# A change to a kernel

A Trainium2 kernel in Tile. Each change is traced through the code before it is run; then its result is given, and at the end why.

## The inputs

From the reference program:

~~~python
D_MODEL = 1024
BATCH = 1
SEQ = 256
DEPTH = 4
N_MIXERS = 3
HEAD_DIM = 64
RMS_EPS = 1e-6
SWA_Q_HEADS = D_MODEL // HEAD_DIM
SWA_KV_HEADS = SWA_Q_HEADS // 4
SWA_WINDOW = 128
ROPE_THETA = 150000.0
GLA_HEADS = 4
GLA_DK = D_MODEL // 2
GLA_DV = D_MODEL
GLA_RANK = 16
GLA_TAU = 16.0
GLA_CHUNK = 64
FOX_HEADS = D_MODEL // HEAD_DIM
FOX_BLOCK = 128
D_FF = -(-8 * D_MODEL // (3 * 256)) * 256
DEPTH_2 = 1
MIX_WIDTH = D_MODEL
WIDTH_A = MIX_WIDTH // 2
WIDTH_B = MIX_WIDTH - WIDTH_A
N_HEADS_A = WIDTH_A // HEAD_DIM
DIFF_V_DIM = 2 * HEAD_DIM
N_HEADS_B = WIDTH_B // DIFF_V_DIM
DILATED_PATTERNS = ((128, 1), (512, 4), (2048, 16))
D_FF_2 = 2816
CONV_WIDTH = 3
NUM_BUCKETS = 32
MAX_DISTANCE = 2048
N_BIAS_HEADS = N_HEADS_A + N_HEADS_B
Q_BLOCK = 128
EPS = 1e-6
NEG = -1e30
PROJ_WIDTH = 3 * WIDTH_A + 2 * N_HEADS_B * 2 * HEAD_DIM + WIDTH_B
_drawn_inputs = setup_inputs
def setup_inputs(seed=0):
    out = dict(first_inputs(seed))
    for name, value in second_inputs(seed + 1).items():
        if name != "x":
            out[name + "_2"] = value
    return out
def setup_inputs(seed=0):
    import zlib
    import numpy as np
    out = dict(_drawn_inputs(seed))
    spreads = {}
    factors = {'swa_sinks': 8.0,
     'gla_b_gate': 5.493,
     'gla_head_norm': 4.97,
     'q_norm_a_2': 8.0,
     'k_norm_a_2': 8.0,
     'q_norm_b_2': 6.807,
     'k_norm_b_2': 6.977,
     'lambda_q1_2': 3.159,
     'lambda_k1_2': 2.955,
     'lambda_q2_2': 16.102,
     'lambda_k2_2': 13.156,
     'conv_b_2': 5.098}
    for name, (base, spread) in spreads.items():
        noise = np.random.default_rng([zlib.crc32(name.encode()), seed]).standard_normal(out[name].shape)
        drawn = base * np.exp(spread * noise) if base else spread * noise
        out[name] = __import__('jax').numpy.asarray(drawn.astype(out[name].dtype))
    for name, factor in factors.items():
        out[name] = (out[name] * factor).astype(out[name].dtype)
    return out
~~~

## The kernel

This version passes the check below. Parts that the changes do not touch are left out, as marked.

~~~python
import math
from collections import deque
from contextlib import ExitStack
import numpy as np
import concourse.bass as bass
import concourse.tile as tile
from concourse import mybir
from concourse.bass import ds, ts
from concourse.masks import make_identity
from concourse._compat import with_exitstack
F32 = mybir.dt.float32
F32R = mybir.dt.float32r
# ... lines 13 to 15 left out
AF = mybir.ActivationFunctionType
ALU = mybir.AluOpType
AX = mybir.AxisListType
PSUM = bass.MemoryType.PSUM
# ... lines 20 to 25 stand in the diff
NF = FF // P
EPS = 1e-6
NEG = -1e30
LAMBDA_INIT = 0.8 - 0.6 * math.exp(-0.3 * 0)
NO_SYNC = mybir.DependencyInfo(mybir.DependencyClass.NoSync, mybir.DependencyReason.DATA)
EXP_FUNCS = (AF.Exp, AF.Ln)
SILU_FUNCS = (AF.Silu,)
PK, PN = 4, 256
CW = 2 * PK * PN
HEADS_IN_FLIGHT = 6
class Chunk:
    def __init__(self, src, a, b):
        self.src, self.a, self.b = src, a, b
        self.raw = None
        self.pieces = [Piece(self, k, min(a, k + PK)) for k in range(0, a, PK)]
class Piece:
    def __init__(self, chunk, k0, k1):
        self.chunk, self.k0, self.k1 = chunk, k0, k1
        self.users, self.hi, self.lo = 0, None, None
    def __call__(self, k, c=slice(None)):
        return self.hi[:, k - self.k0, c], self.lo[:, k - self.k0, c]
class AdaChunk:
    def __init__(self, src):
        self.src, self.users, self.raw = src, 0, None
class Head:
    def __init__(self, gen, ready=lambda: True, pre=None):
        self.gen, self.ready, self.pre = gen, ready, pre
@with_exitstack
def kernel_body(ctx: ExitStack, tc: tile.TileContext, I: dict, out: bass.AP, stop: int = 99):
    nc = tc.nc
    PE, ACT, DVE, POOL = nc.tensor, nc.scalar, nc.vector, nc.gpsimd
    N_RAW, N_PIECE, N_ADA = 3, 4, 3
    const = ctx.enter_context(tc.tile_pool(name="const", bufs=1))
    wraw = ctx.enter_context(tc.tile_pool(name="wraw", bufs=N_RAW))
    whi = ctx.enter_context(tc.tile_pool(name="whi", bufs=N_PIECE))
    wlo = ctx.enter_context(tc.tile_pool(name="wlo", bufs=N_PIECE))
    araw = ctx.enter_context(tc.tile_pool(name="araw", bufs=N_ADA))
    slab = ctx.enter_context(tc.tile_pool(name="slab", bufs=6))
    tmp = ctx.enter_context(tc.tile_pool(name="tmp", bufs=2))
# ... lines 65 to 67 left out
    uid = [0]
    def nm(s):
        uid[0] += 1
        return f"{s}_{uid[0]}"
# ... lines 72 to 78 stand in the diff
        return tm(list(shape), dtype, "k1")
    def sl_tile(shape, dtype, name):
        return slab.tile(shape, dtype, tag="slab", name=nm(name))
    table = [None]
    def act(out_, in_, func, **kw):
        cls = "exp" if func in EXP_FUNCS else "silu" if func in SILU_FUNCS else None
        if cls is not None and table[0] != cls:
            ACT.preload_act_table_set("natural_log_exp_and_others" if cls == "exp" else "silu_and_others")
            table[0] = cls
        return ACT.activation(out_, in_, func, **kw)
    units = []
    sides = []
    lane, lane_on = deque(), []
    def unit(fn, pieces=(), pump=True):
        for p in pieces:
            p.users += 1
        units.append((fn, list(pieces), pump))
    def spawn(gen):
        try:
            next(gen)
            sides.append(gen)
        except StopIteration:
            pass
    def advance(gens):
        for g in list(gens):
            try:
                next(g)
            except StopIteration:
                gens.remove(g)
# ... lines 108 to 121 left out
    def flush_sides():
        while sides:
            advance(sides)
# ... lines 125 to 131 left out
    def pump(splitting=True, weights=10 ** 6):
        moved = True
        while moved:
            moved = False
            raw_live[:] = [c for c in raw_live if any(q.hi is None for q in c.pieces)]
            if loads and len(raw_live) < N_RAW and n_loaded[0] < weights:
                n_loaded[0] += 1
                c = loads.popleft()
                c.raw = wraw.tile([P, c.a, c.b], F32, tag="raw", name=nm("raw"))
# ... lines 141 to 144 left out
            if ada_loads and len(ada_live) < N_ADA:
                c = ada_loads.popleft()
                c.raw = araw.tile([P, CW], F32, tag="ar", name=nm("ar"))
# ... lines 148 to 151 left out
            if splitting and splits and splits[0].chunk.raw is not None and len(piece_live) < N_PIECE:
                q = splits.popleft()
                n = q.k1 - q.k0
                q.hi = whi.tile([P, n, q.chunk.b], F32R, tag="hi", name=nm("hi"))
                q.lo = wlo.tile([P, n, q.chunk.b], F32R, tag="lo", name=nm("lo"))
# ... lines 157 to 163 left out
        for _, pieces, _ in units:
# ... lines 165 to 175 left out
        for fn, pieces, pmp in units:
# ... lines 177 to 187 left out
    ones = const.tile([P, P], F32, tag="ones", name="ones")
# ... lines 189 to 230 left out
    def pcol(name, k=0):
        c0 = col[name] + k
        return pT[:, c0:c0 + 1]
    def pcols(name, n, k=0):
        c0 = col[name] + k
        return pT[:, c0:c0 + n]
# ... lines 237 to 252 left out
    def turn_rows(t, pr):
        pt = ps("T")
        PE.transpose(pt[:, 0:P], pr, ident)
        DVE.tensor_copy(pT[:, t * P:(t + 1) * P], pt[:, 0:P])
    def mm3(o, st, mv, start, stop_):
        (sh, sl), (mh, ml) = st, mv
        PE.matmul(o, sh, mh, start=start, stop=False)
        PE.matmul(o, sh, ml, start=False, stop=False)
        PE.matmul(o, sl, mh, start=False, stop=stop_)
    def split(src, hi, lo):
        ACT.copy(hi, src)
# ... lines 264 to 270 stand in the diff
        yield
        yield
        pt = ps("T")
        for cb in range(4):
            PE.transpose(pt[:, cb * P:(cb + 1) * P], m[:, cb * P:(cb + 1) * P], ident)
        DVE.tensor_tensor(
            mods[l][:, b * 16:(b + 1) * 16].rearrange("p (g c) -> p g c", g=4),
# ... lines 278 to 281 left out
    def ada(n, pump=True):
        for _ in range(n):
            if not ada_queue:
                return
            l, b, kt = ada_queue.popleft()
            w, cname = ada_src[l]
            ch = AdaChunk(w[kt * P:(kt + 1) * P, b * CW:(b + 1) * CW])
            def emit(l=l, b=b, kt=kt, ch=ch, cname=cname):
                if b == 0 and kt == 0:
# ... lines 291 to 298 stand in the diff
                if kt == KT - 1:
# ... lines 300 to 324 stand in the diff
        DVE.tensor_tensor(r, y, y, op=ALU.mult)
        DVE.scalar_tensor_tensor(m, r, -0.5, m, op0=ALU.mult, op1=ALU.mult)
        DVE.scalar_tensor_tensor(r, m, 1.5, y, op0=ALU.add, op1=ALU.mult)
        return r
    def rstd_wide(ps_sum, n):
        w = ps_sum.shape[-1]
        m, yi, t = k1([P, w]), k1([P, w], I32), k1([P, w])
        DVE.tensor_scalar(m, ps_sum, 1.0 / n, EPS, op0=ALU.mult, op1=ALU.add)
        DVE.tensor_scalar(yi, m.bitcast(I32), 1, None, op0=ALU.arith_shift_right)
        DVE.tensor_scalar(yi, yi, -1.0, float(0x5F3759DF), op0=ALU.mult, op1=ALU.add)
        y = yi.bitcast(F32)
        for _ in range(3):
            DVE.scalar_tensor_tensor(t, y, -0.5, m, op0=ALU.mult, op1=ALU.mult)
# ... lines 338 to 403 stand in the diff
    def group_tm(c, evac):
        accs = {}
        for k, pc in enumerate(c.pieces):
            for tb in range(2):
                def emit(k=k, tb=tb, pc=pc):
                    if k == 0:
                        accs[tb] = ps("acc")
                    a = accs[tb][:, 0:c.b]
                    for kk in range(pc.k0, pc.k1):
                        mm3(a, h(kk, slice(tb * P, (tb + 1) * P)), pc(kk), kk == 0, kk == KT - 1)
# ... lines 414 to 427 stand in the diff
            if k == PK:
                drain()
            return mv(k)
# ... lines 431 to 438 stand in the diff
            accs = {}
            for n, ch in enumerate(src):
                for pc in ch.pieces:
                    for i in range(2):
                        def emit(n=n, pc=pc, i=i, c=c, accs=accs):
                            if n == 0 and pc.k0 == 0:
                                accs[i] = ps("acc")
                            a = accs[i][:, 0:S]
                            for kk in range(pc.k0, pc.k1):
                                g = 8 * n + kk
                                mm3(a, pc(kk, slice(i * P, (i + 1) * P)), av(g), g == 0, g == NF - 1)
                            if g == NF - 1:
                                ev(a, 2 * c + i)
                        unit(emit, [pc], pump=not (c == 3 and pc.k1 == NF % 8 and n == 2))
    def ffn_acts():
        st = {}
        def av(f):
            return st["t"][f // 4][:, 0, f % 4, :], st["t"][f // 4][:, 1, f % 4, :]
        def alloc():
            st["t"] = [sl_tile([P, 2, 4, S], F32R, "act") for _ in range(6)]
        return alloc, av
    def act_out(f, sg, u, av):
        a = tm([P, S], F32, "qr")
# ... lines 462 to 487 stand in the diff
        PE.matmul(s[:, 0:P], identb, causal, start=False, stop=True)
        PE.matmul(s[:, P:3 * P], qa(1), ka(2), start=True, stop=False)
        if mask_prev:
            PE.matmul(s[:, P:3 * P], identb, band, start=False, stop=True)
        else:
            PE.matmul(s[:, 2 * P:3 * P], identb, causal, start=False, stop=True)
        sl = (slice(0, P), slice(P, 3 * P))
# ... lines 495 to 524 left out
        pt = tm([P, 512], F32, "pt")
# ... lines 526 to 541 left out
        o["hi"] = sl_tile([P, KT, S], F32R, "ohi")
        o["lo"] = sl_tile([P, KT, S], F32R, "olo")
    cossin = const.tile([P, 2, S], F32, tag="cossin", name="cossin")
    sinks = const.tile([P, 32], F32, tag="sinks", name="sinks")
    def rope(a, scale, dst):
        rt = k1()
        for r in range(4):
            src = 32 * (r ^ 1)
            act(rt[32 * r:32 * r + 32, :], a[src:src + 32, :], AF.Copy, scale=scale if r % 2 else -scale)
        t1 = k1()
        DVE.scalar_tensor_tensor(t1, a, scale, cossin[:, 0, :], op0=ALU.mult, op1=ALU.mult)
# ... lines 553 to 559 stand in the diff
                st["kk"] = sl_tile([P, 4, S], F32, "kk")
                st["v"] = sl_tile([P, 2, PN], F32, "v")
                o_alloc(o)
            kr = k1()
            yield from rope(a, 1.0, kr)
            yield
            for e in range(2):
                for d in range(2):
                    (DVE.tensor_copy if d else ACT.copy)(
                        st["kk"][64 * d:64 * d + 64, 2 * t + e, :], kr[64 * e:64 * e + 64, :])
            yield
            yield
            done.add(("k", t))
# ... lines 573 to 579 left out
        def heads(g):
            for i in range(2):
                res = {}
                for e in range(2):
                    hd = 4 * g + 2 * i + e
                    sl = slice(64 * e, 64 * e + 64)
                    lane.append(Head(causal_head(
                        res, e,
                        lambda b, sl=sl, i=i: st["q", g][sl, i, b * P:(b + 1) * P],
                        lambda n, sl=sl: st["kk"][sl, g, 0:n * P],
                        True, sinks[:, li * 16 + hd:li * 16 + hd + 1],
                        lambda e, b: st["v"][:, b, g * 64:(g + 1) * 64],
                        lambda i=i: (o["hi"][:, 2 * g + i, :], o["lo"][:, 2 * g + i, :])),
                        lambda i=i: {("q", g, i), ("k", g // 2), "v"} <= done))
        def ev_q(i, a, g):
# ... lines 595 to 607 stand in the diff
        ada(2)
# ... lines 609 to 616 stand in the diff
        m = k1()
        DVE.tensor_scalar(m[0:n], a, bias, 0.0, op0=ALU.add, op1=ALU.min)
        act(ab[0:n], ab[0:n], AF.Exp, scale=-1.0)
        act(ab[0:n], ab[0:n], AF.Ln, bias=ones[0:n, 0:1])
        yield
# ... lines 622 to 640 stand in the diff
            o_alloc(o)
            lf = k1([16, S])
            lc = [tm([16, S], F32, "sq") for _ in range(2)]
            def chain():
                yield from log_sigmoid(lf, narrow_rows(), pT[0:16, col["bf"]:col["bf"] + 1], 16)
                yield
                DVE.tensor_tensor_scan(lc[0], ones[0:16, 0:1].to_broadcast([16, S]), lf, 0.0,
                                       op0=ALU.mult, op1=ALU.add)
                DVE.tensor_scalar_mul(lc[1], lc[0], -1.0)
                st["lc"] = lc
            spawn(chain())
        def qk_alloc(c):
            t = sl_tile([66, 2, 4, S], F32, "qk")
# ... lines 654 to 660 left out
        def ev_qk(e, i, a, c):
            if e == 0 and i == 0:
                qk_alloc(c)
                if c:
                    qk_rows(c)
            t = st["qk", c][e]
            for y in range(2):
                sl = slice(64 * y, 64 * y + 64)
                if e == 0:
                    ACT.activation(t[0:64, 2 * i + y, :], a[sl], AF.Copy, scale=0.125)
                else:
                    DVE.tensor_copy(t[0:64, 2 * i + y, :], a[sl])
            if e == 1 and i == 1:
                heads(c)
        def heads(c):
            for i in range(2):
                res = {}
                for e in range(2):
                    hl = 2 * i + e
                    lane.append(Head(causal_head(
                        res, e,
                        lambda b, hl=hl: st["qk", c][0][:, hl, b * P:(b + 1) * P],
                        lambda n, hl=hl: st["qk", c][1][:, hl, 0:n * P],
                        False, None,
                        lambda e, b, i=i: st["v"][:, b, (4 * c + 2 * i + e) * 64:(4 * c + 2 * i + e + 1) * 64],
                        lambda i=i: (o["hi"][:, 2 * c + i, :], o["lo"][:, 2 * c + i, :])),
                        lambda: {("v", c), ("rows", c)} <= done))
        def ev_v(tb, a, c):
# ... lines 689 to 708 stand in the diff
            st["q"], st["k"] = qk[:, 0], qk[:, 1]
            lb = sl_tile([P, 2, 4, S], F32, "lb")
            st["E"], st["b"] = lb[:, 0], lb[:, 1]
            qke = sl_tile([P, 2, 4, S], F32, "qke")
            st["qe"], st["ke"] = qke[:, 0], qke[:, 1]
            st["at"] = sl_tile([P, 4, 3, P], F32, "at")
            st["v"] = sl_tile([P, 2, D], F32, "v")
            st["sr"] = sl_tile([P, KT, S], F32, "sr")
            for hd in range(4):
                for bl in (0, 2):
# ... lines 719 to 725 stand in the diff
            def chain(hd):
                a = ps("S")
                PE.matmul(a[:, 0:S], wg[:, hd * P:(hd + 1) * P], al, start=True, stop=True)
                yield from log_sigmoid(ls[:, hd, :], a[:, 0:S], pcol("bgate", hd), P)
                for y in range(2):
                    sl = slice(y * P, (y + 1) * P)
                    DVE.tensor_tensor_scan(b[:, hd, sl], ones, ls[:, hd, sl], 0.0, op0=ALU.mult, op1=ALU.add)
# ... lines 733 to 738 left out
        def level_products(li):
            qe, ke = (st["q"], st["k"]) if li == 7 else (st["qe"], st["ke"])
            for hp in range(2):
                a = ps("S")
                for y in range(2):
                    hd = 2 * hp + y
                    for bl in range(2):
                        c0 = (2 * y + bl) * P
# ... lines 747 to 764 left out
            a = ps("S")
# ... lines 766 to 783 left out
        def ev_qk(e, i, a, c):
            if e == 0 and i == 0 and c == 0:
                alloc()
            if e == 0:
                ACT.activation(st["q"][:, 2 * c + i, :], a, AF.Copy, scale=float(np.float32(P ** -0.5)))
            else:
                DVE.tensor_copy(st["k"][:, 2 * c + i, :], a)
            if (e, i, c) == (1, 1, 1):
                st["qk"] = True
        def finish_head(hd):
# ... lines 794 to 801 left out
            sq = tm([P, 2, S], F32, "pt")
            ACT.activation(sq, os_, AF.Square)
            yield
            s2 = ps("S")
# ... lines 806 to 809 left out
            for e in range(2):
                t = tm([P, S], F32, "nt")
                DVE.scalar_tensor_tensor(t, os_[:, e, :], pcol("hnorm", e), r, op0=ALU.mult, op1=ALU.mult)
                t2 = k1()
                DVE.tensor_tensor(t2, t, st["sr"][:, 2 * hd + e, :], op=ALU.mult)
                split(t2, o["hi"][:, 2 * hd + e, :], o["lo"][:, 2 * hd + e, :])
        def start_heads():
            drain()
            act(st["sr"], st["sr"], AF.Silu)
# ... lines 819 to 826 stand in the diff
            group_tm(cols(w_in, D + c * PN),
                     lambda tb, a, c=c: ACT.copy(st["v"][:, tb, c * PN:(c + 1) * PN], a))
            ada(1)
        for c in range(4):
            group([cols(w_in, 2 * D + c * PN)],
# ... lines 832 to 839 stand in the diff
        yield
        vec = tm([12, 512], F32, "pt")
        DVE.tensor_tensor(vec, a[0:12, :], m_lg, op=ALU.add)
        nc.gpsimd.dma_start(bias_d, vec)
    def toeplitz(res, key, hd):
# ... lines 845 to 855 left out
        DVE.reduce_sum(ld, lp, axis=AX.X)
# ... lines 857 to 863 left out
        s = ps("S")
# ... lines 865 to 870 left out
        DVE.reduce_max(mx, p, axis=AX.X)
# ... lines 872 to 881 left out
    def transpose_full(p):
        t = ps("T")
        for kb in range(2):
            for n, qb in enumerate((1, 0)):
                PE.transpose(t[:, kb * S + qb * P:kb * S + (qb + 1) * P], p[:, n, kb * P:(kb + 1) * P], ident)
# ... lines 887 to 893 stand in the diff
            st["v"] = [v[:, 0], v[:, 1]]
            o_alloc(o)
            for name in ("q_norm_a_2", "q_norm_b_2"):
                g8[name] = tm([P, 1], F32, "g8" + name, 1)
                DVE.tensor_scalar_mul(g8[name], pcol(name), 0.125)
        def head_norm(a, gcol, dst, key):
            qs = tm([P, S], F32, "qs")
            ACT.copy(qs, a)
            sq = k1()
# ... lines 903 to 910 left out
        def ev_qk(e, i, a, part, c):
            if (part, c, e, i) == (0, 0, 0, 0):
                alloc()
            if e == 0 and i == 0:
                st["qk", part, c] = sl_tile([P, 2, 2, S], F32, "qk")
            sx = "ab"[part]
            gcol = pcol(f"k_norm_{sx}_2") if e else g8[f"q_norm_{sx}_2"]
            spawn(head_norm(a, gcol, st["qk", part, c][:, e, i, :], (part, c, e, i)))
        def ev_v(tb, a, part, c):
# ... lines 920 to 934 left out
        def ops(part, c, i, e):
            sl = slice(64 * e, 64 * e + 64)
            qk = st["qk", part, c]
            return (lambda b: qk[sl, 0, i, b * P:(b + 1) * P]), qk[sl, 1, i, :]
        def head_a(res, e, c, i):
            tp = res.pop(e)
            qa, ka = ops(0, c, i, e)
# ... lines 942 to 958 left out
        def head_b(res, e, c, i):
            hd = 2 * c + i
            qa, ka = ops(1, c, i, e)
# ... lines 962 to 972 left out
            pt = transpose_full(p0)
# ... lines 974 to 980 left out
            sq = k1()
# ... lines 982 to 984 left out
            PE.matmul(s2[:, 0:S], ones, sq, start=True, stop=True)
            r = rstd_wide(s2[:, 0:S], P)
            t = tm([P, S], F32, "nt")
            DVE.scalar_tensor_tensor(t, os_, pcol("subln"), r, op0=ALU.mult, op1=ALU.mult)
# ... lines 989 to 1005 stand in the diff
            y = tm([P, S], F32, "p")
            ACT.activation(y, a, AF.Identity, bias=pcol("convb", f), scale=pcol("convw", 44 + f))
            DVE.scalar_tensor_tensor(y[:, 1:S], a[:, 0:S - 1], pcol("convw", f), y[:, 1:S],
                                     op0=ALU.mult, op1=ALU.add)
            DVE.scalar_tensor_tensor(y[:, 0:S - 1], a[:, 1:S], pcol("convw", 88 + f), y[:, 0:S - 1],
                                     op0=ALU.mult, op1=ALU.add)
            return y
        def ev_v(ci, i, a, f):
# ... lines 1014 to 1016 left out
        def ev_g(ci, i, a, f):
            def chain():
                g = conv(a, NF + f)
                yield
                sg = tm([P, S], F32, "pt")
                act(sg, g, AF.Silu)
                yield from act_out(f, sg, vals.pop(f), av)
            spawn(chain())
# ... lines 1025 to 1035 stand in the diff
    load_rows(0, prs[:, 0, :], nc.sync)
    xr = sl_tile([P, 2, D], F32, "xr")
# ... lines 1038 to 1048 stand in the diff
        load_rows(t, prs[:, t, :], nc.gpsimd)
    nc.gpsimd.dma_start(lmf, I["lmask"])
    m_oh, m_rb = misc[0:32, 0:512], misc[0:32, 1536:1548]
    m_lg, m_lv = misc[0:12, 512:1024], misc[:, 1024:1280].rearrange("p (n d) -> p n d", n=4)
    nc.gpsimd.dma_start(m_oh, I["onehot"])
    nc.gpsimd.dma_start(m_rb, I["rel_bias_2"])
    nc.gpsimd.dma_start(m_lg, I["logc"])
    for n, name in enumerate(("lambda_q1_2", "lambda_k1_2", "lambda_q2_2", "lambda_k2_2")):
        nc.gpsimd.dma_start(m_lv[:, n, :], I[name][0].partition_broadcast(P))
    def load_x():
        for j in range(KT):
            pt = ps("T")
# ... lines 1061 to 1068 stand in the diff
            turn_rows(t, prs[:, t, :])
            yield
        DVE.tensor_copy(lmask, lmf)
        yield
# ... lines 1073 to 1075 left out
    def finish():
        for tb in range(2):
            for hf in range(2):
                pt = ps("T")
                for y in range(4):
                    PE.transpose(pt[:, y * P:(y + 1) * P], x[:, hf * 4 + y, tb * P:(tb + 1) * P], ident)
# ... lines 1082 to 1125 stand in the diff
    f = np.float32
    inv = (1.0 / np.power(f(150000.0), np.arange(0, 64, 2, dtype=f) / f(64))).astype(f)
    ang = (np.arange(S, dtype=f)[:, None] * inv[None, :]).astype(f)
    fr = np.arange(P) % 32
    cossin = np.stack([np.cos(ang.astype(np.float64)).T[fr],
                       np.sin(ang.astype(np.float64)).T[fr]], 1).astype(f)
    lmask = np.zeros((P, 8, P), f)
    a, b = np.arange(P)[:, None], np.arange(P)[None, :]
    for li in range(7):
# ... lines 1135 to 1173 left out
~~~

## The check

Each version is built for the chip and then run in the instruction-level simulator with its race detector on. The run must end, and the outputs must be finite and agree with the reference within bounds. A version can fail by a data race, a semaphore race, a deadlock, NaN or inf, wrong values, a read of memory that it has not written, or a refusal by the build. The simulator fills memory that was never written with NaN and refuses most reads of bytes that still belong to an earlier tile. Tile gives a tile its slot at its first write; tiles of one tag take their slots in the order in which the code first writes them, while other ready work may be reordered; a deadlock over slots is found when the kernel is built.

## Change 1, to the kernel above

~~~diff
--- before.py
+++ after.py
@@ -20,6 +20,7 @@
 DRAM = bass.MemoryType.DRAM
 P = 128
 S = 256
+SX = S + 2
 D = 1024
 KT = D // P
 FF = 2816
@@ -72,7 +73,7 @@
     PS_BUFS = {"acc": 3, "S": 2, "T": 2, "ada": 1}
     def ps(tag):
         return psum.tile([P, 512], F32, tag=tag, name=nm(tag), bufs=PS_BUFS[tag])
-    TM_BUFS = {"k1": 8, "p": 5, "pt": 4, "qr": 3, "nt": 3, "qs": 3, "sq": 2, "ssq": 2, "adam": 1}
+    TM_BUFS = {"k1": 8, "p": 5, "pt": 4, "qr": 3, "nt": 2, "qs": 3, "sq": 2, "ssx": 2, "ssf": 2, "adam": 1}
     def tm(shape, dtype, tag, bufs=2):
         return tmp.tile(shape, dtype, tag=tag, name=nm(tag), bufs=TM_BUFS.get(tag, bufs))
     def k1(shape=(P, S), dtype=F32):
@@ -264,7 +265,7 @@
         DVE.tensor_tensor(lo, src, hi.bitcast(F32), op=ALU.subtract)
     ada_src = [(I["ada_w"][i], "c") for i in range(4)] + [(I["w_ada_2"][0], "c_2")]
     ada_queue = deque((l, b, kt) for l in range(5) for b in range(3) for kt in range(KT))
-    mods, ada_acc, cact = {}, {}, {}
+    mods, ada_acc, cact, crep = {}, {}, {}, {}
     def ada_evac(l, b, acc):
         m = tm([P, 512], F32, "adam")
         ACT.copy(m, acc)
@@ -291,8 +292,11 @@
                     mods[l] = const.tile([P, 48], F32, tag="mod", name=nm("mod"), bufs=2)
                 if kt == 0:
                     ada_acc[0] = ps("ada")
+                    if (l, b) in ((0, 0), (4, 0)):
+                        crep[0] = const.tile([P, KT, 32], F32, tag="crep", name=nm("crep"))
+                        DVE.tensor_copy(crep[0], cact[cname].unsqueeze(2).to_broadcast([P, KT, 32]))
                 acc = ada_acc[0]
-                cl = cact[cname][:, kt, :]
+                cl = crep[0][:, kt, :]
                 for g in range(4):
                     PE.matmul(acc[32 * g:32 * g + 32, :], cl, ch.raw[:, g * 512:(g + 1) * 512],
                               start=(kt == 0), stop=(kt == KT - 1))
@@ -300,25 +304,23 @@
                     spawn(ada_evac(l, b, acc))
             unit(emit, [ch], pump)
     x = const.tile([P, KT, S], F32, tag="x", name="x")
-    hhi = const.tile([P, KT, S], F32R, tag="hhi", name="hhi")
-    hlo = const.tile([P, KT, S], F32R, tag="hlo", name="hlo")
+    hhi = const.tile([P, KT, SX], F32R, tag="hhi", name="hhi")
+    hlo = const.tile([P, KT, SX], F32R, tag="hlo", name="hlo")
     ssq = {}
-    def stat(j):
+    def stat(j, key="x", scale=1.0):
         sq = tm([P, S], F32, "sq")
-        if j < KT - 1:
-            ACT.activation(sq, x[:, j, :], AF.Square)
-            yield
+        ACT.activation(sq, x[:, j, :], AF.Square, scale=scale)
+        yield
+        if j == 0:
+            ssq[key] = sq
         else:
-            DVE.tensor_tensor(sq, x[:, j, :], x[:, j, :], op=ALU.mult)
-        if j == 0:
-            ssq["prev"] = sq
-        else:
-            a = tm([P, S], F32, "ssq")
-            DVE.tensor_tensor(a, ssq["prev"], sq, op=ALU.add)
-            ssq["prev"] = a
-    def rstd(ps_sum, n):
+            a = tm([P, S], F32, "ssx" if key == "x" else "qs")
+            DVE.tensor_tensor(a, ssq[key], sq, op=ALU.add)
+            ssq[key] = a
+    def rstd(ps_sum, n, r=None):
         w = ps_sum.shape[-1]
-        r, m, y = k1([P, w]), k1([P, w]), k1([P, w])
+        m, y = k1([P, w]), k1([P, w])
+        r = k1([P, w]) if r is None else r
         act(r, ps_sum, AF.Ln, bias=eps_t, scale=1.0 / n)
         DVE.tensor_scalar(m, ps_sum, 1.0 / n, EPS, op0=ALU.mult, op1=ALU.add)
         act(y, r, AF.Exp, scale=-0.5)
@@ -338,66 +340,113 @@
             DVE.tensor_tensor(t, t, y, op=ALU.mult)
             DVE.scalar_tensor_tensor(y, t, 1.5, y, op0=ALU.add, op1=ALU.mult)
         return y
-    def x_rstd():
-        flush_sides()
+    def x_sum(key="x"):
         s = ps("T")
-        PE.matmul(s[:, 0:S], ones, ssq["prev"], start=True, stop=True)
-        return rstd(s[:, 0:S], D)
-    def norm_mod(gname, goff, l, which, before, after, mode=False):
-        st = {}
-        def stats():
+        PE.matmul(s[:, 0:S], ones, ssq[key], start=True, stop=True)
+        return s[:, 0:S]
+    class Norm:
+        def __init__(self, gname, goff, l, which, final=None):
+            self.gname, self.goff, self.l, self.which, self.final = gname, goff, l, which, final
+        def prepare(self):
             flush_sides()
-            gs = tm([P, KT], F32, "gs", 2)
-            DVE.scalar_tensor_tensor(gs, mods[l][:, (which + 1) * KT:(which + 2) * KT], 1.0,
-                                     pcols(gname, KT, goff), op0=ALU.add, op1=ALU.mult)
-            st["gs"] = gs
-        def make_h():
-            gs, r = st["gs"], st["r"]
-            sh = mods[l][:, which * KT:(which + 1) * KT]
+            m = mods[self.l]
+            self.gs = tm([P, KT], F32, "gs", 2)
+            DVE.scalar_tensor_tensor(self.gs, m[:, (self.which + 1) * KT:(self.which + 2) * KT], 1.0,
+                                     pcols(self.gname, KT, self.goff), op0=ALU.add, op1=ALU.mult)
+            if self.final:
+                DVE.tensor_tensor(self.gs, self.gs, pcols(self.final, KT), op=ALU.mult)
+            self.sh = sh = m[:, self.which * KT:(self.which + 1) * KT]
+            for e in range(2):
+                ACT.copy(hhi[:, :, S + e], sh)
+                DVE.tensor_tensor(hlo[:, :, S + e], sh, hhi[:, :, S + e].bitcast(F32), op=ALU.subtract)
+        def raw(self, j):
+            spawn(stat(j))
+            if self.final:
+                spawn(stat(j, "f", pcol(self.final, j)))
+            def chain():
+                ACT.activation(hhi[:, j, 0:S], x[:, j, :], AF.Copy, scale=self.gs[:, j:j + 1])
+                yield
+                DVE.scalar_tensor_tensor(hlo[:, j, 0:S], x[:, j, :], self.gs[:, j:j + 1],
+                                         hhi[:, j, 0:S].bitcast(F32), op0=ALU.mult, op1=ALU.subtract)
+            spawn(chain())
+        def stats(self):
+            flush_sides()
+            self.r = r = tm([P, SX], F32, "r")
+            POOL.memset(r[:, S:SX], 1.0)
+            s = x_sum()
+            if self.final:
+                self.r1 = r1 = tm([P, S], F32, "r")
+                rstd(s, D, r1)
+                m = k1()
+                DVE.tensor_tensor(m, r1, r1, op=ALU.mult)
+                DVE.tensor_tensor(m, m, x_sum("f"), op=ALU.mult)
+                rstd(m, D, r[:, 0:S])
+                DVE.tensor_tensor(r[:, 0:S], r[:, 0:S], r1, op=ALU.mult)
+            else:
+                rstd(s, D, r[:, 0:S])
+        def scaled(self, a, n=P):
+            t = k1([P, SX])
+            DVE.tensor_tensor(t[0:n], a[0:n, 0:SX], self.r[0:n], op=ALU.mult)
+            return t[0:n, 0:S], t[0:n, S:S + 1]
+        def whole(self, a, then, n=P):
+            t, b = self.scaled(a, n)
+            def chain():
+                ACT.activation(t, t, AF.Identity, bias=b)
+                yield
+                yield
+                then(t)
+            spawn(chain())
+        def make(self, j0, j1):
             ts = {}
-            for j in range(KT + 1):
-                if j < KT:
+            for j in range(j0, j1 + 1):
+                if j < j1:
                     t = ts[j] = tm([P, S], F32, "nt")
-                    DVE.scalar_tensor_tensor(t, x[:, j, :], gs[:, j:j + 1], r, op0=ALU.mult, op1=ALU.mult)
-                    ACT.activation(hhi[:, j, :], t, AF.Identity, bias=sh[:, j:j + 1])
-                if j:
-                    DVE.scalar_tensor_tensor(hlo[:, j - 1, :], ts.pop(j - 1), sh[:, j - 1:j],
-                                             hhi[:, j - 1, :].bitcast(F32), op0=ALU.add, op1=ALU.subtract)
-        def rs():
-            st["r"] = x_rstd()
-        if mode:
-            unit(rs, pump=mode)
-            ada(before + after, mode)
-            unit(lambda: (stats(), make_h()), pump=False)
-            return
-        ada(before, mode)
-        unit(lambda: (stats(), rs()), pump=False)
-        ada(after, False)
-        unit(make_h, pump=False)
-    def h(j, sl=slice(None)):
+                    DVE.scalar_tensor_tensor(t, x[:, j, :], self.gs[:, j:j + 1], self.r[:, 0:S],
+                                             op0=ALU.mult, op1=ALU.mult)
+                    ACT.activation(hhi[:, j, 0:S], t, AF.Identity, bias=self.sh[:, j:j + 1])
+                if j > j0:
+                    DVE.scalar_tensor_tensor(hlo[:, j - 1, 0:S], ts.pop(j - 1), self.sh[:, j - 1:j],
+                                             hhi[:, j - 1, 0:S].bitcast(F32), op0=ALU.add, op1=ALU.subtract)
+        def final_x(self, j):
+            DVE.scalar_tensor_tensor(x[:, j, :], x[:, j, :], pcol(self.final, j), self.r1,
+                                     op0=ALU.mult, op1=ALU.mult)
+    def hx(j):
+        return hhi[:, j, :], hlo[:, j, :]
+    def h(j, sl=slice(0, S)):
         return hhi[:, j, sl], hlo[:, j, sl]
     def cols(w, c0, n=PN):
         return Chunk(w[:, c0:c0 + n].rearrange("(kt p) n -> p kt n", p=P), KT, n)
-    def group(chunks, evac, mv=h, last=False):
+    def group(chunks, evac, mv=h, last=False, norm=None, first=False, switch=False):
         accs = {}
-        n = max(len(c[1]) if isinstance(c, tuple) else len(c.pieces) for c in chunks)
-        for k in range(n):
+        wide = SX if norm else S
+        mv = hx if norm else mv
+        n = max(len(c.pieces) for c in chunks)
+        steps = [(k, 0, PK) for k in range(n)]
+        if first and switch:
+            steps[-1:] = [(n - 1, 0, 2), (n - 1, 2, PK)]
+        for si, (k, ka, kb) in enumerate(steps):
+            end = si == len(steps) - 1
             for ci, c in enumerate(chunks):
                 pc = c.pieces[k]
                 for i in range(2):
-                    def emit(k=k, ci=ci, i=i, pc=pc):
-                        if k == 0:
+                    def emit(si=si, ka=ka, kb=kb, ci=ci, i=i, pc=pc, end=end):
+                        if si == 0:
                             accs[ci, i] = ps("T" if len(chunks) > 1 and (ci, i) == (1, 1) else "acc")
-                        a = accs[ci, i][:, 0:S]
-                        for kk in range(pc.k0, pc.k1):
+                        a = accs[ci, i][:, 0:wide]
+                        for kk in range(pc.k0 + ka, min(pc.k1, pc.k0 + kb)):
                             mm3(a, pc(kk, slice(i * P, (i + 1) * P)), mv(kk),
                                 kk == 0, kk == chunks[ci].a - 1)
-                        if k == n - 1:
+                        if end:
                             evac(ci, i, a)
-                    unit(emit, [pc], pump=not (last and k == n - 1))
-    def groups(chunks, together, evac):
+                    unit(emit, [pc], pump=not (last and end))
+            if first and si == 0:
+                unit(norm.stats)
+            if switch:
+                lo, hi = k * PK + ka, k * PK + kb
+                unit(lambda lo=lo, hi=hi: norm.make(lo, hi))
+    def groups(chunks, together, evac, **kw):
         if together:
-            group(chunks, evac)
+            group(chunks, evac, **kw)
         else:
             for ci, c in enumerate(chunks):
                 group([c], lambda _, i, a, ci=ci: evac(ci, i, a))
@@ -414,14 +463,17 @@
                     if k == len(c.pieces) - 1:
                         evac(tb, a)
                 unit(emit, [pc])
-    def x_evac(l, which):
+    def x_evac(l, which, nxt):
         def f(a, j):
+            if nxt and j == 0:
+                nxt.prepare()
             g = mods[l][:, which * KT + j:which * KT + j + 1]
             DVE.scalar_tensor_tensor(x[:, j, :], a, g, x[:, j, :], op0=ALU.mult, op1=ALU.add)
-            spawn(stat(j))
+            if nxt:
+                nxt.raw(j)
         return f
-    def out_proj(w, o, l, which):
-        ev = x_evac(l, which)
+    def out_proj(w, o, l, which, nxt):
+        ev = x_evac(l, which, nxt)
         def mv(k):
             return o["hi"][:, k, :], o["lo"][:, k, :]
         def mv2(k):
@@ -431,8 +483,8 @@
         group([cols(w, 0), cols(w, PN)], lambda ci, i, a: ev(a, 2 * ci + i), mv2)
         for c in (2, 3):
             group([cols(w, c * PN)], lambda ci, i, a, c=c: ev(a, 2 * c + i), mv, c == 3)
-    def down_proj(w, av, l, which):
-        ev = x_evac(l, which)
+    def down_proj(w, av, l, which, nxt):
+        ev = x_evac(l, which, nxt)
         for c in range(4):
             src = [Chunk(w[k0 * P:min(NF, k0 + 8) * P, c * PN:(c + 1) * PN].rearrange("(kt p) n -> p kt n", p=P),
                          min(8, NF - k0), PN) for k0 in range(0, NF, 8)]
@@ -462,26 +514,33 @@
         DVE.tensor_tensor(a, sg, u, op=ALU.mult)
         yield
         split(a, *av(f))
-    def ffn(w_gu, w_down, l, ada_at):
+    def ffn(w_gu, w_down, l, norm, nxt, ada_at):
         alloc, av = ffn_acts()
         sgs = {}
         def ev_g(ci, i, a, f):
             if f == 0:
                 alloc()
+            t, b = norm.scaled(a)
             sg = tm([P, S], F32, "pt")
-            act(sg, a, AF.Silu)
+            act(sg, t, AF.Silu, bias=b)
             sgs[f] = sg
         def ev_u(ci, i, a, f):
-            spawn(act_out(f, sgs.pop(f), a, av))
+            t, b = norm.scaled(a)
+            def chain():
+                y = tm([P, S], F32, "qr")
+                DVE.scalar_tensor_tensor(y, t, b, sgs.pop(f), op0=ALU.add, op1=ALU.mult)
+                yield
+                split(y, *av(f))
+            spawn(chain())
         for c in range(NF // 2):
             g, u = cols(w_gu, c * PN), cols(w_gu, FF + c * PN)
             if c == 0:
-                group([g, u], lambda ci, i, a: (ev_u if ci else ev_g)(ci, i, a, i))
+                group([g, u], lambda ci, i, a: (ev_u if ci else ev_g)(ci, i, a, i), norm=norm, first=True)
             else:
-                group([g], lambda ci, i, a, c=c: ev_g(ci, i, a, 2 * c + i))
-                group([u], lambda ci, i, a, c=c: ev_u(ci, i, a, 2 * c + i))
+                group([g], lambda ci, i, a, c=c: ev_g(ci, i, a, 2 * c + i), norm=norm)
+                group([u], lambda ci, i, a, c=c: ev_u(ci, i, a, 2 * c + i), norm=norm)
             ada(ada_at.get(c, 0))
-        down_proj(w_down, av, l, 5)
+        down_proj(w_down, av, l, 5, nxt)
     def softmax_pT(res, e, qa, ka, mask_prev, sink):
         s = ps("S")
         PE.matmul(s[:, 0:P], qa(0), ka(1), start=True, stop=False)
@@ -553,7 +612,7 @@
         yield
         DVE.tensor_tensor(rt, rt, cossin[:, 1, :], op=ALU.mult)
         DVE.tensor_tensor(dst, t1, rt, op=ALU.add)
-    def swa(w_in, w_o, l, li):
+    def swa(w_in, w_o, l, li, norm, nxt):
         st, o, done = {}, {}, set()
         def k_tile(a, t):
             if t == 0:
@@ -595,13 +654,14 @@
             spawn(q_tile(a, g, i))
             if i == 1:
                 heads(g)
-        group([cols(w_in, 1024), cols(w_in, 0)],
-              lambda ci, i, a: ev_q(i, a, 0) if ci else spawn(k_tile(a, i)))
-        ada(2)
         def ev_v(tb, a):
             ACT.copy(st["v"][:, tb, :], a)
             if tb == 1:
                 done.add("v")
+        group([cols(w_in, 1024), cols(w_in, 0)],
+              lambda ci, i, a: norm.whole(a, lambda t: ev_q(i, t, 0) if ci else spawn(k_tile(t, i))),
+              norm=norm, first=True, switch=True)
+        ada(2)
         group_tm(cols(w_in, 1280), ev_v)
         if l == 0:
             unit(lambda: spawn(load_rest()))
@@ -609,8 +669,9 @@
         for g in range(1, 4):
             group([cols(w_in, g * PN)], lambda ci, i, a, g=g: ev_q(i, a, g))
             ada(2)
-        ada(6 if l == 0 else 2)
-        out_proj(w_o, o, l, 2)
+        while ada_queue and ada_queue[0][0] == l:
+            ada(1)
+        out_proj(w_o, o, l, 2, nxt)
     def log_sigmoid(o, a, bias, n):
         ab = k1()
         ACT.activation(ab[0:n], a, AF.Abs, bias=bias)
@@ -622,19 +683,20 @@
         DVE.tensor_tensor(o, m[0:n], ab[0:n], op=ALU.subtract)
     narrow = {}
     def narrow_load(w, c0):
-        wf = k1([P, KT, 16])
-        nc.sync.dma_start(wf, w[:, c0:c0 + 16].rearrange("(kt p) n -> p kt n", p=P))
-        wh = k1([P, 2, KT, 16], F32R)
+        narrow["f"] = wf = tm([P, KT, 16], F32, "qs")
+        nc.gpsimd.dma_start(wf, w[:, c0:c0 + 16].rearrange("(kt p) n -> p kt n", p=P))
+    def narrow_split():
+        wf = narrow["f"]
+        narrow["w"] = wh = tm([P, 2, KT, 16], F32R, "qs")
         ACT.copy(wh[:, 0], wf)
         DVE.tensor_tensor(wh[:, 1], wf, wh[:, 0].bitcast(F32), op=ALU.subtract)
-        narrow["w"] = wh
     def narrow_rows():
         a = ps("acc")
         wh = narrow["w"]
         for j in range(KT):
             mm3(a[0:16, 0:S], (wh[:, 0, j, :], wh[:, 1, j, :]), h(j), j == 0, j == KT - 1)
         return a[0:16, 0:S]
-    def fox(w_in, w_o, l):
+    def fox(w_in, w_o, l, norm, nxt):
         st, o, done = {}, {}, set()
         def gate():
             st["v"] = sl_tile([P, 2, D], F32, "v")
@@ -689,20 +751,26 @@
             ACT.copy(st["v"][:, tb, c * PN:(c + 1) * PN], a)
             if tb == 1:
                 done.add(("v", c))
-        unit(lambda: narrow_load(w_in, 3072))
+        def qk(c):
+            return [cols(w_in, c * PN), cols(w_in, D + c * PN)]
+        unit(narrow_split, pump=False)
+        group(qk(0), lambda ci, i, a: norm.whole(a, lambda t: ev_qk(ci, i, t, 0)), norm=norm, first=True, switch=True)
+        ada(2)
         for c in range(4):
-            groups([cols(w_in, c * PN), cols(w_in, D + c * PN)], c == 0,
-                   lambda ci, i, a, c=c: ev_qk(ci, i, a, c))
-            if c == 0:
+            if c:
+                for ci, ch in enumerate(qk(c)):
+                    group([ch], lambda _, i, a, ci=ci, c=c: ev_qk(ci, i, a, c))
+            else:
                 unit(gate)
             group_tm(cols(w_in, 2 * D + c * PN), lambda tb, a, c=c: ev_v(tb, a, c))
             if c == 0:
                 unit(lambda: (flush_sides(), qk_rows(0)))
-            ada(3 if c == 3 else 2)
-        ada(5)
-        out_proj(w_o, o, l, 2)
+            ada(3)
+        while ada_queue and ada_queue[0][0] == l:
+            ada(1)
+        out_proj(w_o, o, l, 2, nxt)
     lmask = const.tile([P, 8, P], U8, tag="lmask", name="lmask")
-    def gla(w_in, w_gate, w_o, l):
+    def gla(w_in, w_gate, w_o, l, norm, nxt):
         st, o = {}, {}
         def alloc():
             qk = sl_tile([P, 2, 4, S], F32, "qk")
@@ -719,7 +787,7 @@
                     POOL.memset(st["at"][:, hd, bl, :], 0.0)
         def gate():
             wg = tm([16, 512], F32, "p")
-            nc.sync.dma_start(wg, w_gate)
+            nc.gpsimd.dma_start(wg, w_gate)
             al = k1([16, S])
             ACT.copy(al, narrow_rows())
             ls, b = st["E"], st["b"]
@@ -819,8 +887,10 @@
             o_alloc(o)
             for hd in range(4):
                 lane.append(Head(finish_head(hd)))
-        unit(lambda: narrow_load(w_in, 3072))
-        group([cols(w_in, 0), cols(w_in, 512)], lambda ci, i, a: ev_qk(ci, i, a, 0))
+        unit(narrow_split, pump=False)
+        group([cols(w_in, 0), cols(w_in, 512)], lambda ci, i, a: norm.whole(a, lambda t: ev_qk(ci, i, t, 0)),
+              norm=norm, first=True, switch=True)
+        ada(2)
         unit(gate)
         group([cols(w_in, PN), cols(w_in, 512 + PN)], lambda ci, i, a: ev_qk(ci, i, a, 1))
         for c in range(4):
@@ -832,8 +902,9 @@
                   lambda ci, i, a, c=c: ACT.copy(st["sr"][:, 2 * c + i, :], a))
             ada(1)
         unit(start_heads)
-        ada(6)
-        out_proj(w_o, o, l, 2)
+        while ada_queue and ada_queue[0][0] == l:
+            ada(1)
+        out_proj(w_o, o, l, 2, nxt)
     def bias_rows():
         a = ps("T")
         PE.matmul(a[0:12, :], m_rb, m_oh, start=True, stop=True)
@@ -887,7 +958,7 @@
         pt = tm([P, 512], F32, "pt")
         ACT.copy(pt, t)
         return pt
-    def second_mixer(w_in, w_out, l):
+    def second_mixer(w_in, w_out, l, norm, nxt):
         st, o, done, g8 = {}, {}, set(), {}
         def alloc():
             v = sl_tile([P, 2, 2, 512], F32, "v")
@@ -989,17 +1060,24 @@
             t2 = k1()
             DVE.tensor_scalar_mul(t2, t, 1.0 - LAMBDA_INIT)
             split(t2, o["hi"][:, 4 + hd, :], o["lo"][:, 4 + hd, :])
+        def qk(part, c):
+            return [cols(w_in, 1536 * part + c * PN), cols(w_in, 1536 * part + 512 + c * PN)]
+        group(qk(0, 0), lambda ci, i, a: norm.whole(a, lambda t: ev_qk(ci, i, t, 0, 0)),
+              norm=norm, first=True, switch=True)
+        ada(1)
         for part in range(2):
-            base = 1536 * part
             for c in range(2):
-                groups([cols(w_in, base + c * PN), cols(w_in, base + 512 + c * PN)], part == c == 0,
-                       lambda ci, i, a, part=part, c=c: ev_qk(ci, i, a, part, c))
-                group_tm(cols(w_in, base + 1024 + c * PN),
+                if part or c:
+                    for ci, ch in enumerate(qk(part, c)):
+                        group([ch], lambda _, i, a, ci=ci, part=part, c=c: ev_qk(ci, i, a, part, c))
+                group_tm(cols(w_in, 1536 * part + 1024 + c * PN),
                          lambda tb, a, part=part, c=c: ev_v(tb, a, part, c))
+                for j in range(2):
+                    unit(lambda j=4 * part + 2 * c + j: norm.final_x(j))
                 ada(2)
-        ada(8)
-        out_proj(w_out, o, l, 2)
-    def conv_ffn(w_up, w_down, l):
+        ada(len(ada_queue))
+        out_proj(w_out, o, l, 2, nxt)
+    def conv_ffn(w_up, w_down, l, norm):
         alloc, av = ffn_acts()
         vals = {}
         def conv(a, f):
@@ -1025,11 +1103,12 @@
         for c in range(NF // 2):
             v, g = cols(w_up, c * PN), cols(w_up, FF + c * PN)
             if c == 0:
-                group([v, g], lambda ci, i, a: (ev_g if ci else ev_v)(ci, i, a, i))
+                group([v, g], lambda ci, i, a: norm.whole(a, lambda t: (ev_g if ci else ev_v)(ci, i, t, i)),
+                      norm=norm, first=True, switch=True)
             else:
                 group([v], lambda ci, i, a, c=c: ev_v(ci, i, a, 2 * c + i))
                 group([g], lambda ci, i, a, c=c: ev_g(ci, i, a, 2 * c + i))
-        down_proj(w_down, av, l, 5)
+        down_proj(w_down, av, l, 5, None)
     early = sl_tile([P, 16, P], F32, "early")
     prs, lmf = early[:, 0:NPT, :], early[:, 8:16, :]
     misc = sl_tile([P, 2048], F32, "misc")
@@ -1038,11 +1117,9 @@
     nc.scalar.dma_start(xr, I["x"][0].rearrange("(t p) d -> p t d", p=P))
     turn_rows(0, prs[:, 0, :])
     for name in ("c", "c_2"):
-        ca = tm([P, KT], F32, "ca", 2)
+        ca = const.tile([P, KT], F32, tag="ca" + name, name=nm("ca"))
         act(ca, pcols(name, KT), AF.Silu)
-        cr = const.tile([P, KT, 32], F32, tag="crep" + name, name="crep" + name)
-        DVE.tensor_copy(cr, ca.unsqueeze(2).to_broadcast([P, KT, 32]))
-        cact[name] = cr
+        cact[name] = ca
     nc.gpsimd.dma_start(cossin, I["cossin"])
     nc.gpsimd.dma_start(sinks, I["swa_sinks"].rearrange("l h -> (l h)").partition_broadcast(P))
     for t in range(1, NPT):
@@ -1061,8 +1138,6 @@
             for tb in range(2):
                 PE.transpose(pt[:, tb * P:(tb + 1) * P], xr[:, tb, j * P:(j + 1) * P], ident)
             ACT.copy(x[:, j, :], pt[:, 0:S])
-            spawn(stat(j))
-            advance(sides)
     bias_d = dram.tile([12, 512], F32, tag="bias", name="bias_d")
     def load_rest():
         for t in range(1, NPT):
@@ -1082,44 +1157,34 @@
                 t = tm([P, 512], F32, "pt")
                 ACT.copy(t, pt)
                 nc.sync.dma_start(out[0, tb * P:(tb + 1) * P, hf * 512:(hf + 1) * 512], t)
-    for l in range(4):
-        if l >= stop:
-            break
-        if l == 0:
-            ada(3, 0)
-            unit(load_x, pump=0)
-            norm_mod("gain", 0, l, 0, 2, 3, 2)
+    def raw_x():
+        norms[0].prepare()
+        for j in range(KT):
+            norms[0].raw(j)
+            advance(sides)
+    norms = []
+    for l in range(min(stop, 4)):
+        norms.append(Norm("gain", 2 * l * KT, l, 0))
+        norms.append(Norm("gain", (2 * l + 1) * KT, l, 3))
+    norms += [Norm("n1", 0, 4, 0, "final"), Norm("n2", 0, 4, 3)] if stop >= 5 else [None]
+    ada(3, 0)
+    unit(load_x, pump=0)
+    ada(5, 2)
+    unit(raw_x, pump=False)
+    for l in range(min(stop, 4)):
+        n1, n2, n3 = norms[2 * l:2 * l + 3]
+        if l in (0, 3):
+            swa(I["swa_w_in"][l // 3], I["swa_w_o"][l // 3], l, l // 3, n1, n2)
+        elif l == 1:
+            gla(I["gla_w_in"][0], I["gla_w_gate_up"][0], I["gla_w_o"][0], l, n1, n2)
         else:
-            norm_mod("gain", (2 * l) * KT, l, 0, 1, 2)
-        if l in (0, 3):
-            swa(I["swa_w_in"][l // 3], I["swa_w_o"][l // 3], l, l // 3)
-        elif l == 1:
-            gla(I["gla_w_in"][0], I["gla_w_gate_up"][0], I["gla_w_o"][0], l)
-        else:
-            fox(I["fox_w_in"][0], I["fox_w_o"][0], l)
-        while ada_queue[0][0] == l:
-            ada(1)
-        norm_mod("gain", (2 * l + 1) * KT, l, 3, 1, 2)
-        ffn(I["ffn_w_gu"][l], I["ffn_w_down"][l], l, {c: 1 for c in (1, 3, 5, 7, 9)})
+            fox(I["fox_w_in"][0], I["fox_w_o"][0], l, n1, n2)
+        for w in ([I["gla_w_in"][0]], [I["fox_w_in"][0]], [], [])[l]:
+            unit(lambda w=w: narrow_load(w, 3072))
+        ffn(I["ffn_w_gu"][l], I["ffn_w_down"][l], l, n2, n3, {c: 1 for c in range(1, 9)})
     if stop >= 5:
-        fr = {}
-        def final_stats():
-            fr["r"] = x_rstd()
-        def final_scale():
-            for j in range(KT):
-                DVE.scalar_tensor_tensor(x[:, j, :], x[:, j, :], pcol("final", j), fr["r"],
-                                         op0=ALU.mult, op1=ALU.mult)
-                spawn(stat(j))
-                advance(sides)
-        ada(1, False)
-        unit(final_stats, pump=False)
-        ada(3, False)
-        unit(final_scale, pump=False)
-        norm_mod("n1", 0, 4, 0, 2, 2)
-        second_mixer(I["w_in_2"][0], I["w_out_2"][0], 4)
-        ada(len(ada_queue))
-        norm_mod("n2", 0, 4, 3, 0, 0)
-        conv_ffn(I["w_up_2"][0], I["w_down_2"][0], 4)
+        second_mixer(I["w_in_2"][0], I["w_out_2"][0], 4, norms[8], norms[9])
+        conv_ffn(I["w_up_2"][0], I["w_down_2"][0], 4, norms[9])
     unit(lambda: (flush_sides(), finish()))
     run_units()
 def _constants():
~~~

### Trace

Step 1. Hunks in order.
- `SX = S + 2` (258).
- TM_BUFS: "nt" 3 to 2, "ssq" becomes "ssx" and "ssf"; "sq" stays 2.
- `crep` moves into one const tile, rebuilt at (0,0) and (4,0).
- hhi/hlo widen to 258 columns.
- `stat` gains a key and a scale, and `rstd` a target.
- Class `Norm` replaces `norm_mod`: tags "gs", "r", "k1", "nt".
- `group` gains norm, first, switch and 258-column accumulators.
- `x_evac`, `out_proj` and `down_proj` take `nxt`.
- ffn scales after the matmul.
- The mixers run their first group raw, then switch.
- `narrow_load` splits in two, on tag "qs", loaded by gpsimd.
- `final_x` enters the second mixer.
- `ca` becomes a const tile.
- load_x loses its stat, and `raw_x` is added.
- The driver loop is rebuilt around `norms`.

Step 2. PSUM width. An accumulator `accs[ci, i][:, 0:wide]` is 258 fp32 = 1032 bytes, inside a 2048-byte bank. Its moving operand `hhi[:, j, :]` has 258 columns, under 512. Start and stop follow `kk == 0` and `kk == chunks[ci].a - 1`. With the split steps (0,0,4), (1,0,2), (1,2,4) the kk values are 0..3, 4..5, 6..7, so each group starts once and stops once.

Step 3. Algebra. Raw columns hold x*gs and columns 256 and 257 hold sh. `scaled` multiplies by r, with `POOL.memset(r[:, S:SX], 1.0)` making the tail 1. The bias is column 256 of the product, W·sh. Adding it gives W(x*gs*r + sh), the old h. POOL writes SBUF here, which is legal.

Step 4. Does the first step read hhi/hlo before they are written? Step 0 reads j = 0..3. `raw(j)` writes hhi at spawn and hlo one advance later. On layer 0 `raw_x` calls `advance(sides)` after each j. In the projections j = 0..3 are evacuated well before the last two groups, and `norm.stats`, with its `flush_sides()`, precedes the reads of j = 4..7. The advance calls inside the unit loop are left out. In down_proj and out_proj, `prepare` flushes only before j = 0, so the hlo of j = 1..3 rests on unseen advances, though many units lie between.

Step 5. Does `make` overwrite raw rows still needed? make(0,4) follows the step that read 0..3, then make(4,6), then make(6,8). It writes only 0:S, so the shift columns survive. Tile orders these write-after-read pairs.

Step 6. Modulation availability. Block b covers columns 16b..16b+15. The first norm of a layer needs 0..15, hence b = 0, eight ada units. `ada_at` is 1 for c in 1..8, exactly eight, with NF // 2 = 11 steps. Layer 0 has 3 + 5 = 8 before `raw_x`. The second norm needs 24..39, which `while ada_queue and ada_queue[0][0] == l` supplies before out_proj; `prepare` flushes the evacuation. Two mod slots cover l and l+1.

Step 7. crep. Single slot, first built from `cact["c"]`; the (4,0) build comes after every layer 3 ada unit. The old tile's readers are all emitted earlier, so the slot can be released.

Step 8. The "r" tag, bufs 2 by default. Ordinary norms hold one. The final norm holds r and r1; r's last reader is `make`, r1's last is `final_x(7)`, both ahead of the n2 `stats` that takes a third. The final_x units come after `make(6, 8)` has read the unscaled x.

Step 9. Tag "sq" (bufs 2) in an ordinary norm. j = 0: `sq = tm([P, S], F32, "sq")` takes slot 0 and `ssq[key] = sq` keeps it. j = 1: slot 1, then `DVE.tensor_tensor(a, ssq[key], sq, op=ALU.add)` reads both and writes an "ssx" tile, freeing both. j = 2..7 need one sq slot each and two ssx slots. This closes.

Step 10. The same tag in the norm with `final`. `norms += [Norm("n1", 0, 4, 0, "final"), ...]` is index 8, and layer 3 takes `norms[6:9]`, so n3 is that norm and goes to `ffn(..., n2, n3, ...)`, then to down_proj and x_evac. `if stop >= 5` holds with the default 99. At j = 0, `raw` runs:
- `spawn(stat(j))`: sq A, slot 0, written by ACT;
- `spawn(stat(j, "f", pcol(self.final, j)))`: sq B, slot 1.
On their next advance, `ssq["x"] = A` and `ssq["f"] = B`. Neither is copied into another tag.

Step 11. j = 1. `spawn(stat(1))` emits the Square into sq C, its first write, so C needs a slot. Slot 0 belongs to A. Who reads A last? The add `ssq["x"] + sq` of stat(1), whose other operand is C, so it waits on the Square that writes C. Slot 1 belongs to B. B's only reader is the "f" add of stat(1), whose other operand is sq D, first written after C on the same tag. So C waits for A or B, A waits for C, and B waits for D, which comes behind C. Could another order break this? Tiles of one tag are first written in code order, so D cannot pass C, and even D would need a slot held by A or B. Could A be released early? Its release depends on all accessors, the add included. Could `key` pick another tag for sq? No: the tag is the literal "sq" for both keys; only `a` differs ("ssx" or "qs"). `TM_BUFS.get(tag, bufs)` returns 2. The cycle stands on every schedule.

Step 12. Accumulators for "f". They rotate in "qs" with 3 slots and need 2; the entry "ssf" is never requested. The narrow tiles on "qs" belong to layers 1 and 2, finished by then.

Step 13. `rstd` on the final path. m (k1) is SBUF input to Ln, its target `r[:, 0:S]` is SBUF, and `DVE.tensor_tensor(m, m, x_sum("f"))` has one PSUM input. Legal. r2 comes from r1² times the sum of (final·x)², and the product r·r1 matches gs, which includes final.

Step 14. k1 pressure in `whole`. The four t tiles of a first group, rope's rt and t1 and `k_tile`'s kr are taken from the same 8.

Step 15. Space. hhi and hlo add 128 bytes, one crep (1024 bytes) and one "nt" slot (1024) go, and "r" adds about 2 KiB. The total cannot be formed from the printed lines.

Step 16. Ranking. The slot cycle on "sq" in layer 3's down projection is certain and is met while the kernel is being scheduled, before any simulated value exists. Unseen k1 pressure would fail the same way. The forecast is a deadlock over slots, found at build.

Verdict before the run: it deadlocks (chance of passing: 4 in 100).

### Result

The version deadlocked.

~~~text
DeadlockException: Deadlock detected!
Tile qr_2778_16334 (needed by I-16335, InstDMACopy from kernel.py::919) is waiting for a slot of tag 'qr' of pool 'tmp' (bufs=3); all of that tag's slots are held by qr_2761_16292, qr_2762_16294, qr_2771_16315.
Tile raw_2614_15405 (needed by I-15406, InstDMACopy from kernel.py::142) is waiting for a slot of tag 'raw' of pool 'wraw' (bufs=3); all of that tag's slots are held by raw_2590_15216, raw_2597_15276, raw_2602_15334.
Tile sq_2608_15391 (needed by I-15392, InstActivation from kernel.py::312) is waiting for a slot of tag 'sq' of pool 'tmp' (bufs=2); all of that tag's slots are held by sq_2606_15378, sq_2607_15380.
If the tiles on a line above must be live at the same time, raise bufs= for their tag or give some of them another tag.
  line 1235, in kernel: with _tile.TileContext(nc) as tc:
~~~

## Trying a fix

Steps 10 and 11 found it: sq_2606 and sq_2607 are the two j = 0 squares and sq_2608, at I-15392, is C. The `qr` and `raw` lines are likely downstream waits. The "f" squares need slots apart from the "x" squares; "nt" is free then and costs no space.

~~~diff
--- before.py
+++ after.py
@@ -309,5 +309,5 @@
     ssq = {}
     def stat(j, key="x", scale=1.0):
-        sq = tm([P, S], F32, "sq")
+        sq = tm([P, S], F32, "sq" if key == "x" else "nt")
         ACT.activation(sq, x[:, j, :], AF.Square, scale=scale)
         yield
~~~

Each sum now has two slots for its squares, as in the ordinary norms that were scheduled. `make` takes "nt" only after `stats` has flushed the sums, and layer 3's feed-forward requests none, so the two uses follow one another and no space is added. The risk is a second fault in the second mixer or `conv_ffn`, on "k1" or "qr", since the first deadlock stopped scheduling before them. That leaves a pass likely, not certain. Chance of passing: 80 in 100.

The patched version passed the check.

The run confirms that the slot cycle is gone and that no second fault follows; the patched version was not run on a chip. The patch cures the fault and gives up no part of the change. The forecast's "the first deadlock stopped scheduling before them" is too wide for "qr": three `qr` tiles already held slots. That "nt" is free then rests partly on left-out head lines.

## Why change 1 failed

The rule comes from the check's text: a tile takes its slot at its first write, in code order within a tag. So a tag must hold every value kept across a step, plus what is needed before the first of them can be released. Before the change one sum ran at a time, `final_scale` included: its kept first square left one of the two "sq" slots free.

On a chip. The build stops while the instructions are being ordered, so no program exists and nothing reaches a chip.

The trace in hindsight. The forecast was right, and step 11 decided it. Step 4 is slightly wrong: `prepare` flushes before `nxt.raw(0)` spawns its chain, so the hlo of j = 0 rests on the left-out advances too, not only that of j = 1..3. Steps 9 and 10 hold. Step 14 is wrong that `k_tile` is partly left out: `rope` is printed in full and `k_tile` as far as `done.add(("k", t))`, while the body of `q_tile` is not printed. Step 4 rested in part on left-out advances and step 14 on the left-out `q_tile`; step 15 could form no total. The patched version keeps the lines those steps concern, so its pass settles steps 14 and 15 for the simulator and the build; for step 4 it shows only that the outputs agree with the reference within bounds. The "ssf" entry of step 12 is still unused, and harmless.

To carry over. When a second interleaved instance of a coroutine is added on one tag, count the tiles that all the instances together keep across steps, plus the new ones needed before the first of them can be released. Kept first values that share the scratch tag can fill all its slots.
